# Two latent-attention transformer blocks followed by an mLSTM and HGRN block

A Trainium2 kernel in raw Bass, and a series of changes to it. Each change is traced through the code, then its result is given.

The sync engine streams weight items from HBM into three slots, and the Tensor engine multiplies them into eight PSUM banks that the Scalar and Vector engines empty. Each engine runs one long hand-written program, and counting semaphores such as `acc_ready`, `x_updated` and `hidden_b` order the engines against each other. In `mlstm` the Vector engine masks and weighs the decay matrices in `ml_decay`, and the Scalar engine applies `Exp` to them, over eight steps of head and direction. In `conv_ffn` 22 pairs pass through two buffer sets, each with its own `raw_b` and `acc_b`: `move` fills a set, `convolve` adds 16 taps, `gate` applies Silu, and `finish` writes the product to `arena`. `down_product` then reads `arena`, and `update` adds the gated result to `x`.

## The inputs

The reference program's inputs, by name, type and shape:

~~~text
x: float32 [1, 256, 1024]
c: float32 [1, 1024]
ctx: float32 [1, 256, 1024]
c_ctx: float32 [1024]
w_ada: float32 [2, 1024, 9216]
b_ada: float32 [2, 9216]
norm_w: float32 [2, 3, 1024]
w_ffn1_in: float32 [2, 1024, 5632]
w_ffn1_out: float32 [2, 2816, 1024]
w_ffn2_in: float32 [2, 1024, 5632]
w_ffn2_out: float32 [2, 2816, 1024]
w_in: float32 [2, 1024, 1952]
q_norm_w: float32 [2, 256]
kv_norm_w: float32 [2, 128]
w_uq: float32 [2, 256, 768]
w_ukv: float32 [2, 128, 1024]
conv_w: float32 [2, 3, 512]
w_out: float32 [2, 1024, 1024]
final_norm_w: float32 [1024]
c_2: float32 [1, 1024]
ctx_2: float32 [1, 256, 1024]
c_ctx_2: float32 [1024]
w_mod_2: float32 [1, 1024, 6144]
b_mod_2: float32 [1, 6144]
norm1_w_2: float32 [1, 1024]
w_in_2: float32 [1, 1024, 4624]
mlstm_gate_b_2: float32 [1, 16]
mlstm_conv_w_2: float32 [1, 3, 3, 1024]
mlstm_norm_w_2: float32 [1, 512]
hgrn_lb_logits_2: float32 [2, 2, 512]
hgrn_norm_w_2: float32 [1, 512]
w_out_2: float32 [1, 1024, 1024]
norm2_w_2: float32 [1, 1024]
w_up_2: float32 [1, 1024, 5632]
ffn_conv_w_2: float32 [1, 3, 3, 5632]
w_down_2: float32 [1, 2816, 1024]
final_norm_w_2: float32 [1024]
~~~

## The kernel

This version passes the check below. Parts that the changes do not touch are left out, as marked.

~~~python
from contextlib import ExitStack
import numpy as np
import concourse.bass as bass
from concourse import mybir
F32 = mybir.dt.float32
U32 = mybir.dt.uint32
ACT = mybir.ActivationFunctionType
ALU = mybir.AluOpType
AX_X = mybir.AxisListType.X
P = 128
D = 1024
KC = D // P
CTX, LAT = 256, 256
T = CTX + LAT
FF = 2816
FC = FF // P
DEPTH = 2
N_MOD, N_MOD_2 = 9, 6
HEADS, NOPE, ROPE, VD = 8, 64, 32, 64
QK = NOPE + ROPE
QR, KVR = 256, 128
CONV = 512
GRID = 64
ROWS = LAT // GRID
EPS = 1e-6
SCALE = QK ** -0.5
ITEM = 512
RING = 3
MH = 4
MSCALE = P ** -0.5
NEG = -1.0e30
def _columns(parts):
    at, where = 0, {}
    for name, n in parts:
        where[name] = (at, n)
        at += n
    return where, at
PARAMS, N_PARAMS = _columns(
# ... lines 39 to 44 left out
LEVELS = 7
CONSTS, N_CONSTS = _columns(
    [("ident", P), ("ones", P), ("sum_rows", 2), ("perm", P), ("cos", LAT), ("sin", LAT), ("eps", 1),
     ("level", (LEVELS + 1) * P), ("causal", 2 * P), ("row_of", 8 * P), ("col_of", 8 * 8)])
FFN_IN = FF // (ITEM // 2)
# ... lines 50 to 58 left out
N_USED = at
N_ITEMS = -(-at // RING) * RING
PROJECTIONS = {
# ... lines 62 to 64 left out
def build_program(nc, stream, x_in, ctx2_in, params_in, consts_in, out, until=None):
    with ExitStack() as stack:
        def sb(name, shape):
            return stack.enter_context(nc.sbuf_tensor(name, shape, F32))
# ... lines 69 to 82 left out
        bank = [stack.enter_context(nc.psum_tensor(f"bank{b}", [P, 512], F32)) for b in range(8)]
        sems = {}
        def sem(name):
            if name not in sems:
                sems[name] = stack.enter_context(nc.semaphore(name))
            return sems[name]
        def param(name, a=0, n=None):
            first, width = PARAMS[name]
            return params[:, first + a:first + a + (width - a if n is None else n)]
        def const(name, a=0, n=None, rows=P):
            first, width = CONSTS[name]
            return consts[0:rows, first + a:first + a + (width - a if n is None else n)]
        ident, ones = const("ident"), const("ones")
        def slot_of(item):
            return item % RING
# ... lines 98 to 101 left out
        SWIGLU = [f"ffn{n}{i}" for i in range(DEPTH) for n in (1, 2)]
        MIXERS = [f"mix{i}" for i in range(DEPTH)]
        UPDATES = [f"{s}{i}" for i in range(DEPTH) for s in ("ffn1", "mix", "ffn2")]
        BANKED = list(UPDATES) + ["mix_b", "ffn_b"]
        UPDATES += ["final1", "mix_b", "ffn_b"]
        NORMS = [(f"norm{n + 1}{i}", 3 * i + n, CTX if i == DEPTH - 1 and n == 2 else 0)
# ... lines 108 to 110 left out
        NORM_AT = {name: n for n, (name, _, _) in enumerate(NORMS)}
        UPDATED = {name: updates for name, updates, _ in NORMS}
        START = {name: t0 for name, _, t0 in NORMS}
        def normed(name, t0):
            return KC * sum(1 for n, (other, _, first) in enumerate(NORMS)
                            if n <= NORM_AT[name] and first <= t0 and not other.startswith("final"))
        class Chain:
            def __init__(self, engine, name):
                self.engine, self.sem, self.n = engine, sem(name), 0
            def mark(self, instruction):
                self.n += 1
                instruction.then_inc(self.sem, 1)
                return self.n
            def wait(self, n):
                self.engine.wait_ge(self.sem, n)
            def link(self, instruction):
                self.wait(self.mark(instruction))
# ... lines 128 to 135 left out
        SCORE_BANKS = (2, 4, 5)
# ... lines 137 to 160 left out
        floor_rows = [squares[0:MH, 2, CTX:], squares[0:MH, 1, LAT:]]
        u_cols = small[:, 0:2 * 4 * MH]
        bounds = small[:, 40:56].rearrange("p (k d c) -> p k d c", k=2, d=2)
        UNITS_B = [(name, c) for name in PROJECTIONS for c in range(4)]
        WIDE = ("ml_k", "hg_zf", "hg_zb")
        HG_STAGES = ["ctx0", "ctx1"] + list(range(LEVELS + 1)) + ["diagonal"]
        N_TAPS = 2 * 8
        UP_B = 2 * FFN_IN
        raw_b = [[arena[:, 24 + e, part * LAT:(part + 1) * LAT] for part in range(2)] for e in range(2)]
        acc_b = [[arena[:, 26 + e, part * LAT:(part + 1) * LAT] for part in range(2)] for e in range(2)]
        def lat_valid(direction, c):
            if direction == 0:
                return c * P, LAT
            return 0, (c + 1) * P
        def taps(rows, cols):
            for dy in (-1, 0, 1):
# ... lines 177 to 181 left out
        FOLLOWING = {0: "norm10", 1: "norm11", "b": "norm_a"}
        PREVIOUS = {1: (0, N_MOD * D // ITEM), "b": (1, N_MOD * D // ITEM)}
        def attention_units(t0):
            return [(hd, tc, CTX if tc * P < CTX else T) for hd in range(HEADS) for tc in range(t0 // P, T // P)]
        def h_scaled_before(name):
            return KC * sum(1 for n, (other, _, _) in enumerate(NORMS)
                            if n < NORM_AT[name] and not other.startswith("final"))
        def modulation(name, kc, which):
# ... lines 190 to 193 left out
            shift = KC * 3 * j + kc
            return scales[:, KC * j + kc, which:which + 1], mod[:, shift, which:which + 1]
        n_rounds = N_ITEMS // RING if until is None else -(-ITEMS["mod"] // RING)
        block = stack.enter_context(nc.Block())
        @block.sync
        def _(sp):
            sp.dma_start(params[:, :], params_in).then_inc(loaded, 16)
            sp.dma_start(consts[:, :], consts_in).then_inc(loaded, 16)
            sp.dma_start(x[:, :, :], x_in).then_inc(loaded, 16)
            for s in range(RING):
                sp.dma_start(slots[s][:, :, :], stream[s]).then_inc(item_full[s], 16)
            with sp.Fori(1, n_rounds) as i:
                for s in range(RING):
                    sp.wait_ge(item_begun, i * RING + (s + 2 - RING))
                    sp.dma_start(slots[s][:, :, :], stream[i * RING + s]).then_inc(item_full[s], 16)
            for s in range(RING):
                sp.wait_ge(item_full[s], 16 * n_rounds)
            if until is None:
                for part in range(2):
                    sp.wait_ge(x_updated, KC * (UPDATED["final2"]) + 4 * (part + 1))
                    sp.dma_start(out[:, 4 * part:4 * part + 4, :], x[:, 4 * part:4 * part + 4, CTX:])\
                        .then_inc(sem("stored"), 16)
                sp.wait_ge(sem("stored"), 32)
            else:
                sp.wait_ge(x_updated, KC * (3 * DEPTH + 1))
                sp.dma_start(out, x[:, :, CTX:]).then_inc(sem("stored"), 16)
                sp.wait_ge(sem("stored"), 16)
        @block.tensor
        def _(pe):
            def await_item(item, rounds=0):
                pe.wait_ge(item_full[item % RING], rounds * 16 + 16 * (item // RING + 1))
            def begins(product, when=True):
                if when:
                    product.then_inc(item_begun, 1)
                return product
            def conditioning(tag, first, n):
                if tag != 0:
                    pe.wait_ge(x_updated, KC * UPDATED[FOLLOWING[tag]])
                pe.sem_inc(sem(f"mod_turned{tag}"), 3)
                pe.wait_ge(sem(f"cond_ready{tag}"), 1)
                with pe.Fori(0, n // 3) as i:
                    for j in range(3):
                        await_item(first + j, i)
                        pe.wait_ge(sem(f"mod_row{tag}"), i * 3 + (j + 1))
                        for kc in range(KC):
                            g = 32 * (kc % 4)
                            last = begins(nc.tensor.matmul(bank[4 + j][g:g + 32, :], cond[:, kc, :],
                                                           slots[(first + j) % RING][:, kc, :], start=kc < 4,
                                                           stop=kc >= 4), kc == 0)
                        last.then_inc(sem(f"mod_sum{tag}"), 1)
                    for j in range(3):
                        pe.wait_ge(sem(f"mod_row{tag}"), i * 3 + (j + 4))
                        for q in range(4):
                            last = nc.tensor.matmul(bank[7][:, bass.ds(i * 24 + (8 * j + 2 * q), 2)],
                                                    mod_rows[:, j, q * P:(q + 1) * P], const("sum_rows"),
                                                    start=True, stop=True)
                        last.then_inc(sem(f"mod_turned{tag}"), 1)
# ... lines 251 to 261 left out
            def swiglu(name, norm, up, down):
                f, t0 = SWIGLU.index(name), START[norm]
                await_normed(norm, t0)
                def pairs(slot, item_in_stage):
                    for sub in range(2):
                        pe.wait_ge(sem("hidden_ready"), item_in_stage * 2 + (2 * FFN_IN * f + sub + 1))
                        for gv in range(2):
                            for kc in range(KC):
                                at = gv * (ITEM // 2) + sub * P
                                last = begins(nc.tensor.matmul(bank[2 * sub + gv][:, 0:T - t0], slots[slot][:, kc, at:at + P],
                                                               h[:, kc, t0:], start=kc == 0, stop=kc == KC - 1),
                                              sub == gv == kc == 0)
                        last.then_inc(sem("pair_ready"), 1)
                looped = FFN_IN // RING
                with pe.Fori(0, looped) as i:
                    for j in range(RING):
                        await_item(up + j, i)
# ... lines 279 to 284 left out
            def down_product(down, hidden, t0):
                for half in range(2):
                    for g in range(3):
                        item, chunks = down + 3 * half + g, min(KC, FC - KC * g)
                        await_item(item)
                        for q in range(4):
                            for kc in range(chunks):
                                last = begins(nc.tensor.matmul(bank[q if half else 4 + q][:, 0:T - t0],
                                                               slots[item % RING][:, kc, q * P:(q + 1) * P],
                                                               hidden[:, KC * g + kc, t0:], start=g == 0 and kc == 0,
                                                               stop=g == 2 and kc == chunks - 1), q == kc == 0)
                            if g == 2:
                                last.then_inc(sem("acc_ready"), 1)
# ... lines 298 to 452 left out
            def mlstm():
# ... lines 454 to 460 left out
                last.then_inc(sem("u_turned"), 1)
                pe.wait_ge(sem("u_cols"), 1)
                pe.wait_ge(sem("conv_silu"), 2)
                pe.wait_ge(sem("hg_out_moved"), MH)
                def maxima(n):
# ... lines 466 to 468 left out
                    nc.tensor.matmul(bank[2 + d][:, 0:LAT], const("row_of", hd * P, P, rows=MH), m_rows[d], start=True, stop=True)\
                        .then_inc(sem("ml_max"), 1)
                def scores(hd):
                    if hd:
                        pe.wait_ge(sem("ml_weighted"), 2 * hd)
                    for c in range(4):
                        last = nc.tensor.matmul(bank[c // 2][:, c % 2 * LAT:(c % 2 + 1) * LAT], k_ml[:, hd, c * P:(c + 1) * P],
# ... lines 476 to 480 left out
                for n in range(2 * MH):
                    hd, d = n // 2, n % 2
                    pe.wait_ge(sem("ml_weighted"), n + 1)
                    if n >= 2:
                        pe.wait_ge(sem("ml_num_moved"), n - 1)
# ... lines 486 to 515 left out
            def conv_ffn():
                await_normed("norm_b", CTX)
                def pairs(slot, item_in_stage):
                    for sub in range(2):
                        pe.wait_ge(sem("up_moved"), item_in_stage * 2 + (sub + 1))
                        for gv in range(2):
                            for kc in range(KC):
                                at = gv * (ITEM // 2) + sub * P
                                last = begins(nc.tensor.matmul(bank[2 * sub + gv][:, 0:LAT], slots[slot][:, kc, at:at + P],
                                                               h[:, kc, CTX:], start=kc == 0, stop=kc == KC - 1),
                                              sub == gv == kc == 0)
                        last.then_inc(sem("up_sum"), 1)
                pe.sem_inc(sem("up_moved"), 2)
                up = ITEMS["up"]
                looped = FFN_IN // RING
                with pe.Fori(0, looped) as i:
                    for j in range(RING):
                        await_item(up + j, i)
                        pairs((up + j) % RING, i * RING + j)
                for j in range(looped * RING, FFN_IN):
                    await_item(up + j)
                    pairs((up + j) % RING, j)
                pe.wait_ge(sem("hidden_b"), UP_B + 1)
                down_product(ITEMS["down"], arena, CTX)
            pe.wait_ge(loaded, 48)
            pe.sem_inc(sem("hidden_ready"), 2)
            for i in range(DEPTH):
                conditioning(i, ITEMS[f"ada{i}"], N_MOD * D // ITEM)
                norm_sum(f"norm1{i}")
                swiglu(f"ffn1{i}", f"norm1{i}", ITEMS[f"up1{i}"], ITEMS[f"down1{i}"])
                norm_sum(f"norm2{i}")
                mla_and_conv(i)
                norm_sum(f"norm3{i}")
                swiglu(f"ffn2{i}", f"norm3{i}", ITEMS[f"up2{i}"], ITEMS[f"down2{i}"])
            norm_sum("final1")
            if until is None:
                conditioning("b", ITEMS["mod"], N_MOD_2 * D // ITEM)
                norm_sum("norm_a")
# ... lines 554 to 560 left out
                conv_ffn()
                norm_sum("final2")
        @block.scalar
        def _(act):
            def conditioning(tag, name, n):
                act.sem_inc(sem(f"mod_row{tag}"), 3)
                act.wait_ge(sem(f"cond_zero"), 1)
                if tag != 0:
                    act.wait_ge(sem(f"mod_turned{PREVIOUS[tag][0]}"), PREVIOUS[tag][1] + 3)
                nc.scalar.activation(cond[:, :, 0:2], param(name).rearrange("p (k c) -> p k c", c=2), ACT.Silu)\
                    .then_inc(sem(f"cond_ready{tag}"), 1)
                with act.Fori(0, n // 3) as i:
                    for j in range(3):
                        act.wait_ge(sem(f"mod_sum{tag}"), i * 3 + (j + 1))
                        act.wait_ge(sem(f"mod_turned{tag}"), i * 3 + (j + 1))
                        nc.scalar.activation(mod_rows[:, j, :], bank[4 + j][:, :], ACT.Copy).then_inc(sem(f"mod_row{tag}"), 1)
            def norm(name):
                n, t0, u = NORM_AT[name], START[name], UPDATED[name]
                for kc in range(KC):
                    if KC * u + kc >= 0 and u > 0:
                        act.wait_ge(x_updated, KC * (u - 1) + kc + 1)
                    if KC * n + kc >= 4:
                        act.wait_ge(sem("square_used"), KC * n + kc - 3)
# ... lines 584 to 587 left out
                if name.startswith("final") or t0:
                    return
                which = 1
                for kc in range(KC):
# ... lines 592 to 597 left out
                def pairs(item_in_stage):
                    for sub in range(2):
                        act.wait_ge(sem("pair_ready"), item_in_stage * 2 + (2 * FFN_IN * f + sub + 1))
                        nc.scalar.activation(arena[:, item_in_stage * 2 + sub, t0:], bank[2 * sub][:, 0:T - t0], ACT.Silu)\
                            .then_inc(sem("silu_ready"), 1)
# ... lines 603 to 692 left out
            def hgrn():
                for n, stage in enumerate(HG_STAGES):
                    q, k = hg_factor[n % 2]
                    if stage in ("ctx0", "ctx1"):
# ... lines 697 to 700 left out
                        for hd in range(MH):
                            total = decay[d][:, hd, CTX - 1:CTX] if d == 0 else decay[d][:, hd, 0:1]
                            last = nc.scalar.activation(k[:, hd, :], decay[d][:, hd, 0:CTX], ACT.Exp, bias=total, scale=-1.0)
                            own.mark(last) if hd < MH - 1 else None
                        own.wait(own.n)
                        last.then_inc(sem("hg_exp"), 1)
                    elif stage != "diagonal":
                        act.wait_ge(sem("hg_differences"), n - 1)
                        nc.scalar.activation(hg_factors[n % 2], hg_factors[n % 2], ACT.Exp).then_inc(sem("hg_exp"), 1)
                for hd in range(MH):
                    act.wait_ge(sem("hg_product"), 2)
                    if hd >= 2:
                        act.wait_ge(sem("hg_out_sum"), hd - 1)
                    nc.scalar.activation(hg_ctx_scores[:, hd % 2, :], bank[hd][:, :], ACT.Copy).then_inc(sem("hg_ctx_moved"), 1)
                for hd in range(MH):
                    act.wait_ge(sem("hg_out_sum"), hd + 1)
                    nc.scalar.activation(hg_out[:, hd, :], bank[4 + hd][:, 0:LAT], ACT.Copy).then_inc(sem("hg_out_moved"), 1)
            def mlstm():
                for n in range(2 * MH):
                    hd, d = n // 2, n % 2
                    act.wait_ge(sem("ml_masked"), n + 1)
                    open_chunk = (2, P, LAT) if d == 0 else (3, 0, P)
                    for c, a, b in ((0, 0, LAT), (1, 0, LAT), open_chunk):
                        u = u_cols[:, MH * (4 * d + c) + hd:MH * (4 * d + c) + hd + 1]
                        nc.scalar.activation(ml_decay[d][:, c, a:b], bank[2 + d][:, a:b], ACT.Exp, bias=u, scale=-1.0)\
                            .then_inc(sem("ml_open"), 1)
                    for c in range(2):
                        block_ = ml_decay[d][:, 2 + c, c * P:(c + 1) * P]
                        last = nc.scalar.activation(block_, block_, ACT.Exp)
                        if c == 0:
                            own.mark(last)
                    own.wait(own.n)
                    last.then_inc(sem("ml_decayed"), 1)
                    if n >= 1:
                        num_out(n - 1)
                num_out(2 * MH - 1)
                for d in range(2):
                    nc.scalar.activation(ml_floor[:, d * LAT:(d + 1) * LAT], floor_rows[d], ACT.Exp).then_inc(sem("ml_floor"), 1)
            def num_out(n):
                act.wait_ge(sem("ml_num_sum"), n + 1)
                nc.scalar.activation(ml_num[:, n // 2, n % 2 * LAT:(n % 2 + 1) * LAT], bank[4 + n % 2][:, 0:LAT], ACT.Copy)\
                    .then_inc(sem("ml_num_moved"), 1)
            def head_norms():
                for j in range(8):
                    if j < MH:
                        act.wait_ge(sem("ml_out"), j + 1)
                    source = ml_out[:, j, :] if j < MH else hg_out[:, j - MH, :]
                    nc.scalar.activation(out_squares[:, j, :], source, ACT.Square).then_inc(sem("out_square"), 1)
                act.wait_ge(sem("out_norm_sum"), 1)
                nc.scalar.activation(out_rms, bank[4][0:8, 0:LAT], ACT.Sqrt, bias=const("eps", rows=8), scale=1.0 / P)\
                    .then_inc(sem("out_rms"), 1)
            def conv_ffn():
                def move(sub, p, first=False):
                    act.wait_ge(sem("up_sum"), p + 1)
                    if not first:
                        act.wait_ge(sem("hidden_b"), p)
                    for part in range(2):
                        own_sum = bank[2 * sub + part][:, 0:LAT]
                        nc.scalar.activation(raw_b[sub][part], own_sum, ACT.Copy).then_inc(sem("up_copied"), 1)
                        centre = params[:, bass.ds(p + (PARAMS["ffn_conv"][0] + 4 * 2 * FC + part * FC), 1)]
                        last = nc.scalar.activation(acc_b[sub][part], own_sum, ACT.Copy, scale=centre)
                        if part == 0:
                            last.then_inc(sem("up_copied"), 1)
                    last.then_inc(sem("up_moved"), 1)
                def gate(sub, p):
                    act.wait_ge(sem("tap"), p * N_TAPS + N_TAPS)
                    nc.scalar.activation(acc_b[sub][0], acc_b[sub][0], ACT.Silu).then_inc(sem("gate_b"), 1)
                move(0, 0, True)
                with act.Fori(0, (UP_B - 2) // 2) as i:
                    for sub in (1, 0):
                        p = i * 2 + (1 if sub else 2)
                        move(sub, p)
                        gate(1 - sub, i * 2 + (0 if sub else 1))
                move(1, UP_B - 1)
                gate(0, UP_B - 2)
                gate(1, UP_B - 1)
            act.wait_ge(loaded, 48)
            for i in range(DEPTH):
# ... lines 779 to 785 left out
            norm("final1")
            if until is None:
                conditioning("b", "c2", N_MOD_2 * D // ITEM)
                act.wait_ge(sem("ctx2_loaded"), 16)
# ... lines 790 to 795 left out
                conv_ffn()
                norm("final2")
        @block.vector
        def _(dve):
            own = Chain(dve, "vector_own")
            def conditioning(tag, n, bias, norms, halves):
                dve.wait_ge(sem(f"mod_turned{tag}"), n + 3)
                chunks = n * ITEM // P
                own.link(nc.vector.tensor_tensor(mod[:, 0:chunks, :], bank[7][:, 0:2 * chunks].rearrange("p (n c) -> p n c", c=2),
                                                 param(bias).unsqueeze(2).broadcast_to([P, chunks, 2]), ALU.add))
                for j, (name, first) in enumerate(norms):
                    last = nc.vector.scalar_tensor_tensor(scales[:, KC * j:KC * (j + 1), :], mod[:, first:first + KC, :], 1.0,
                                                          param(*name).unsqueeze(2).broadcast_to([P, KC, 2]), ALU.add, ALU.mult)
                    own.mark(last)
                for j, (first, factor) in enumerate(halves):
                    own.mark(nc.vector.tensor_scalar(gates[:, KC * j:KC * (j + 1), :], mod[:, first:first + KC, :], factor, None, ALU.mult))
                own.wait(own.n)
                nc.vector.memset(small[:, 63:64], 0.0).then_inc(sem("mod_ready"), 1)
            def norm(name):
# ... lines 815 to 817 left out
                if name.startswith("final"):
                    weight = "final1" if name == "final1" else "final2"
                    for kc in range(KC):
                        nc.vector.scalar_tensor_tensor(x[:, kc, t0:], x[:, kc, t0:], param(weight, kc, 1), rinv[:, t0:],
                                                       ALU.mult, ALU.mult).then_inc(x_updated, 1)
                    return
                for kc in range(KC + 1):
# ... lines 825 to 833 left out
                def pairs(item_in_stage):
                    for sub in range(2):
                        dve.wait_ge(sem("silu_ready"), item_in_stage * 2 + (2 * FFN_IN * f + sub + 1))
                        hidden = arena[:, item_in_stage * 2 + sub, t0:]
                        nc.vector.tensor_tensor(hidden, hidden, bank[2 * sub + 1][:, 0:T - t0], ALU.mult)\
                            .then_inc(sem("hidden_ready"), 1)
# ... lines 840 to 845 left out
            def update(name, t0, gate):
                before = KC * BANKED.index(name)
                for kc in range(KC):
                    dve.wait_ge(sem("acc_ready"), before + kc + 1)
                    acc = bank[kc - 4 if kc >= 4 else 4 + kc]
                    for start, which in ((0, 1), (CTX, 0)):
                        if start >= t0:
                            last = nc.vector.scalar_tensor_tensor(x[:, kc, start:start + CTX], acc[:, start - t0:start - t0 + CTX],
                                                                  gate(kc)[:, which:which + 1], x[:, kc, start:start + CTX],
                                                                  ALU.mult, ALU.add)
                    last.then_inc(x_updated, 1)
            def mla_and_conv(i):
                tag, t0 = MIXERS[i], CTX if i == DEPTH - 1 else 0
# ... lines 859 to 893 left out
                R = slice(NOPE, QK)
# ... lines 895 to 906 left out
                for n in range(len(units) + 3):
# ... lines 908 to 915 left out
                    if 0 <= m < len(units):
# ... lines 917 to 919 left out
                        nc.vector.tensor_scalar(probs[:, m % 3, 0:keys], probs[:, m % 3, 0:keys], small[:, 16 + m % 4:17 + m % 4],
                                                None, ALU.mult).then_inc(sem(f"prob{tag}"), 1)
                    m = n - 3
                    if 0 <= m < len(units):
# ... lines 924 to 966 left out
                    def weight(tap, c):
                        return param("qk_conv", KC * tap + 4 * group + c, 1)
# ... lines 969 to 984 left out
            def hgrn():
# ... lines 986 to 990 left out
                for d in range(2):
                    for c in range(4):
                        dve.wait_ge(sem("log_decay"), 4 * d + c + 1)
                        for s in range(2):
                            part = decay[d][:, c, s * CTX:(s + 1) * CTX]
                            part = part[:, ::-1] if d else part
                            nc.vector.tensor_tensor_scan(part, part, part, 0.0, ALU.add, ALU.bypass).then_inc(sem("decay_summed"), 1)
                dve.wait_ge(sem("decay_summed"), 16)
                dve.wait_ge(sem("qk_conv"), 8)
                own.wait(own.n)
                def blocks(a, size):
                    return a.rearrange("p h (n two b) -> p h n two b", two=2, b=size)
# ... lines 1003 to 1039 left out
                def place(n):
                    stage = HG_STAGES[n]
                    dve.wait_ge(sem("hg_product"), n + 1)
                    for c in range(2):
# ... lines 1044 to 1046 left out
                        else:
                            level = LEVELS if stage == "diagonal" else stage
                            mask = const("level", level * P, P).bitcast(U32).unsqueeze(1).broadcast_to([P, MH, P])
                            last = nc.vector.copy_predicated(hg_scores[:, :, c, c * P:(c + 1) * P], mask, scores)
                        if c == 0:
                            own.mark(last)
# ... lines 1053 to 1066 left out
            def mlstm():
                dve.wait_ge(sem("u_turned"), 1)
                nc.vector.tensor_copy(u_cols, bank[2][:, 0:2 * 4 * MH]).then_inc(sem("u_cols"), 1)
                dve.wait_ge(sem("u_cols"), 1)
                def mask(n):
                    hd, d = n // 2, n % 2
                    dve.wait_ge(sem("ml_max"), n + 1)
                    for c in range(2):
                        u = u_cols[:, MH * (4 * d + 2 + c) + hd:MH * (4 * d + 2 + c) + hd + 1]
                        last = nc.vector.scalar_tensor_tensor(ml_decay[d][:, 2 + c, c * P:(c + 1) * P], const("causal", d * P, P), u,
                                                              bank[2 + d][:, c * P:(c + 1) * P], ALU.add, ALU.subtract)
                        if c == 0:
                            own.mark(last)
                    own.wait(own.n)
                    last.then_inc(sem("ml_masked"), 1)
                def weigh(n):
                    hd, d = n // 2, n % 2
                    dve.wait_ge(sem("ml_score"), hd + 1)
                    dve.wait_ge(sem("ml_decayed"), n + 1)
                    if n >= 2:
                        dve.wait_ge(sem("ml_num_sum"), n - 1)
                    own.mark(nc.vector.scalar_tensor_tensor(ml_weight[d][:, 0:2, :], bank[0][:, :].rearrange("p (c t) -> p c t", c=2), MSCALE,
                                                            ml_decay[d][:, 0:2, :], ALU.mult, ALU.mult))
                    for c in range(2):
                        a, b = lat_valid(d, c)
                        last = nc.vector.scalar_tensor_tensor(ml_weight[d][:, 2 + c, a:b], bank[1][:, c * LAT + a:c * LAT + b], MSCALE,
                                                              ml_decay[d][:, 2 + c, a:b], ALU.mult, ALU.mult)
                        if c == 0:
                            own.mark(last)
                    own.wait(own.n)
                    last.then_inc(sem("ml_weighted"), 1)
                mask(0)
                for n in range(2 * MH):
                    if n + 1 < 2 * MH:
                        mask(n + 1)
                    weigh(n)
                dve.wait_ge(sem("ml_num_sum"), 2 * MH)
                for d in range(2):
                    own.mark(nc.vector.tensor_copy(ml_den[:, d * LAT:(d + 1) * LAT], bank[6 + d][0:MH, 0:LAT]))
                own.wait(own.n)
                own.link(nc.vector.scalar_tensor_tensor(ml_den, ml_den, -1.0, ml_den, ALU.mult, ALU.max))
                dve.wait_ge(sem("ml_floor"), 2)
                own.link(nc.vector.tensor_tensor(ml_den, ml_den, ml_floor, ALU.max))
                nc.vector.reciprocal(ml_den, ml_den).then_inc(sem("ml_den_ready"), 1)
                dve.wait_ge(sem("ml_num_moved"), 2 * MH)
                for hd in range(MH):
                    dve.wait_ge(sem("ml_den_spread"), hd + 1)
                    own.link(nc.vector.tensor_tensor(ml_num[:, hd, :], ml_num[:, hd, :], bank[hd][:, :], ALU.mult))
                    nc.vector.tensor_tensor(ml_out[:, hd, :], ml_num[:, hd, 0:LAT], ml_num[:, hd, LAT:], ALU.add).then_inc(sem("ml_out"), 1)
            def head_norms():
# ... lines 1117 to 1126 left out
            def conv_ffn():
                def convolve(sub, p):
                    k = 0
                    dve.wait_ge(sem("up_moved"), p + 3)
                    for tap, (ro, co), (ri, ci) in taps(ROWS, GRID):
                        for part in range(2):
                            raw = raw_b[sub][part].rearrange("p (r c) -> p r c", c=GRID)
                            acc = acc_b[sub][part].rearrange("p (r c) -> p r c", c=GRID)
                            w = params[:, bass.ds(p + (PARAMS["ffn_conv"][0] + tap * 2 * FC + part * FC), 1)]
                            if k >= 2:
                                dve.wait_ge(sem("tap"), p * N_TAPS + (k - 1))
                            last = nc.vector.scalar_tensor_tensor(acc[:, ro, co], raw[:, ri, ci], w, acc[:, ro, co], ALU.mult, ALU.add)
                            last.then_inc(sem("tap"), 1)
                            k += 1
                def finish(sub, p):
                    dve.wait_ge(sem("gate_b"), p + 1)
                    nc.vector.tensor_tensor(arena[:, p, CTX:], acc_b[sub][0], acc_b[sub][1], ALU.mult).then_inc(sem("hidden_b"), 1)
                dve.sem_inc(sem("hidden_b"), 1)
                convolve(0, 0)
                with dve.Fori(0, (UP_B - 2) // 2) as i:
                    for sub in (1, 0):
                        convolve(sub, i * 2 + (1 if sub else 2))
                        finish(1 - sub, i * 2 + (0 if sub else 1))
                convolve(1, UP_B - 1)
                finish(0, UP_B - 2)
                finish(1, UP_B - 1)
            dve.wait_ge(loaded, 48)
            nc.vector.memset(cond[:, :, :], 0.0).then_inc(sem("cond_zero"), 1)
            for i in range(DEPTH):
                t0 = CTX if i == DEPTH - 1 else 0
                conditioning(i, N_MOD * D // ITEM, f"b_ada{i}",
                             [((f"norm{i}", KC * j, KC), KC * (3 * j + 1)) for j in range(3)],
                             [(KC * (3 * j + 2), 1.0 if j == 1 else 0.5) for j in range(3)])
# ... lines 1160 to 1169 left out
            norm("final1")
            if until is None:
                conditioning("b", N_MOD_2 * D // ITEM, "b_mod", [(("norm_a",), KC), (("norm_b",), 4 * KC)],
                             [(2 * KC, 1.0), (5 * KC, 1.0)])
# ... lines 1174 to 1183 left out
                update("ffn_b", CTX, gate(1))
                norm("final2")
        @block.gpsimd
        def _(pool):
            for i in range(DEPTH):
                tag = MIXERS[i]
                pool.wait_ge(sem(f"roped{tag}"), 1)
                nc.gpsimd.tensor_copy(k_heads[NOPE:QK, :, :], q_heads[NOPE:QK, HEADS, :].unsqueeze(1).broadcast_to([ROPE, HEADS, T]))\
                    .then_inc(sem(f"key_rope{tag}"), 1)
            if until is None:
                pool.wait_ge(x_updated, KC * UPDATED["norm_a"])
                pool.dma_start(x[:, :, 0:CTX], ctx2_in).then_inc(sem("ctx2_loaded"), 16)
                pool.wait_ge(sem("ctx2_loaded"), 16)
def columns(v):
    v = np.asarray(v)
    return v.reshape(-1, P).T
def lay_params(a):
    out = np.zeros((P, N_PARAMS), np.float32)
    def put(name, value, rows=P):
        first, width = PARAMS[name]
        out[0:rows, first:first + value.shape[1]] = value
    for i in range(DEPTH):
        put(f"norm{i}", columns(a["norm_w"][i].reshape(-1)))
        put(f"b_ada{i}", columns(a["b_ada"][i]))
        put(f"q_norm{i}", columns(a["q_norm_w"][i]))
        put(f"kv_norm{i}", columns(a["kv_norm_w"][i]))
        put(f"conv{i}", columns(a["conv_w"][i].reshape(-1)))
    put("final1", columns(a["final_norm_w"]))
    put("c1", np.stack([columns(a["c"][0]), columns(a["c_ctx"])], 2).reshape(P, -1))
    put("c2", np.stack([columns(a["c_2"][0]), columns(a["c_ctx_2"])], 2).reshape(P, -1))
    put("b_mod", columns(a["b_mod_2"][0]))
    put("norm_a", columns(a["norm1_w_2"][0]))
    put("norm_b", columns(a["norm2_w_2"][0]))
    gate_b = np.zeros((P, 1), np.float32)
    w_gate = np.zeros((KC, P, P), np.float32)
    g0 = 4 * MH * P
    for j in range(4):
        gate_b[32 * j:32 * j + MH, 0] = a["mlstm_gate_b_2"][0, MH * j:MH * (j + 1)]
        w_gate[:, :, 32 * j:32 * j + MH] = a["w_in_2"][0][:, g0 + MH * j:g0 + MH * (j + 1)].reshape(KC, P, MH)
    put("gate_b", gate_b)
    put("w_gate", w_gate.transpose(1, 0, 2).reshape(P, -1))
    put("qk_conv", columns(a["mlstm_conv_w_2"][0].reshape(-1)))
    put("ml_norm", columns(a["mlstm_norm_w_2"][0]))
    put("lb", columns(a["hgrn_lb_logits_2"].reshape(-1)))
    put("hg_norm", columns(a["hgrn_norm_w_2"][0]))
    put("ffn_conv", columns(a["ffn_conv_w_2"][0].reshape(-1)))
    put("final2", columns(a["final_norm_w_2"]))
    return out
def lay_consts():
    out = np.zeros((P, N_CONSTS), np.float32)
    def put(name, value, first_row=0):
        first, _ = CONSTS[name]
        out[first_row:first_row + value.shape[0], first:first + value.shape[1]] = value
    put("ident", np.eye(P, dtype=np.float32))
    put("ones", np.ones((P, P), np.float32))
    put("sum_rows", (np.arange(P)[:, None] % 32 == np.arange(2)[None, :]).astype(np.float32))
    put("eps", np.full((P, 1), EPS, np.float32))
    axis, half = ROPE // 2, ROPE // 4
    inv = np.float32(10000.0) ** (-np.arange(0, axis, 2, dtype=np.float32) / np.float32(axis))
    t = np.arange(LAT)
    angle = np.concatenate([np.outer(inv, (t // GRID).astype(np.float32))] * 2
                           + [np.outer(inv, (t % GRID).astype(np.float32))] * 2)
    put("cos", np.cos(angle), NOPE)
    put("sin", np.sin(angle), NOPE)
    perm = np.zeros((P, P), np.float32)
    for d in range(ROPE):
        low = d % axis < half
        perm[NOPE + (d + half if low else d - half), NOPE + d] = -1.0 if low else 1.0
    put("perm", perm)
    s, t = np.arange(P)[:, None], np.arange(P)[None, :]
    for j in range(LEVELS):
        put_at = (s >> (j + 1) == t >> (j + 1)) & (s >> j != t >> j)
        out[:, CONSTS["level"][0] + j * P:CONSTS["level"][0] + (j + 1) * P] = put_at
    out[:, CONSTS["level"][0] + LEVELS * P:CONSTS["level"][0] + (LEVELS + 1) * P] = s == t
    put("causal", np.concatenate([np.where(s <= t, 0.0, NEG), np.where(s >= t, 0.0, NEG)], 1).astype(np.float32))
    for j in range(8):
        out[j, CONSTS["row_of"][0] + j * P:CONSTS["row_of"][0] + (j + 1) * P] = 1.0
        out[:, CONSTS["col_of"][0] + 8 * j + j] = 1.0
    return out
def lay_stream(a):
    out = np.zeros((N_ITEMS, P, KC, ITEM), np.float32)
    def rows(w):
        return w.reshape(-1, P, w.shape[1]).transpose(1, 0, 2)
    def by_columns(first, w):
        for j in range(-(-w.shape[1] // ITEM)):
            part = rows(w[:, j * ITEM:(j + 1) * ITEM])
            out[first + j, :, 0:part.shape[1], 0:part.shape[2]] = part
    def gate_and_value(first, w):
        for j in range(FFN_IN):
            out[first + j, :, :, 0:ITEM // 2] = rows(w[:, j * ITEM // 2:(j + 1) * ITEM // 2])
            out[first + j, :, :, ITEM // 2:] = rows(w[:, FF + j * ITEM // 2:FF + (j + 1) * ITEM // 2])
    def down(first, w):
        for half in range(2):
            for g in range(3):
                part = rows(w[g * KC * P:(g + 1) * KC * P, half * ITEM:(half + 1) * ITEM])
                out[first + 3 * half + g, :, 0:part.shape[1], :] = part
    for i in range(DEPTH):
        by_columns(ITEMS[f"ada{i}"], a["w_ada"][i])
        gate_and_value(ITEMS[f"up1{i}"], a["w_ffn1_in"][i])
        down(ITEMS[f"down1{i}"], a["w_ffn1_out"][i])
        w = a["w_in"][i]
        latents = np.zeros((D, ITEM), np.float32)
        latents[:, 0:QR + KVR] = w[:, 0:QR + KVR]
        latents[:, QR + KVR + NOPE:QR + KVR + QK] = w[:, QR + KVR:QR + KVR + ROPE]
        by_columns(ITEMS[f"in{i}"], latents)
        by_columns(ITEMS[f"in{i}"] + 1, w[:, QR + KVR + ROPE:])
        flat = out[ITEMS[f"uqkv{i}"]].reshape(P, KC * ITEM)
        flat[:, 0:2 * HEADS * QK] = rows(a["w_uq"][i]).reshape(P, -1)
        flat[:, 2 * HEADS * QK:2 * HEADS * QK + HEADS * (NOPE + VD)] = a["w_ukv"][i]
        by_columns(ITEMS[f"out{i}"], a["w_out"][i])
        gate_and_value(ITEMS[f"up2{i}"], a["w_ffn2_in"][i])
        down(ITEMS[f"down2{i}"], a["w_ffn2_out"][i])
    by_columns(ITEMS["mod"], a["w_mod_2"][0])
    w, width = a["w_in_2"][0], MH * P
    hg = 4 * width + 4 * MH
    for j, first in enumerate(PROJECTIONS.values()):
        by_columns(ITEMS["in"] + j, w[:, first(width, hg):first(width, hg) + width])
    by_columns(ITEMS["out"], a["w_out_2"][0])
    gate_and_value(ITEMS["up"], a["w_up_2"][0])
    down(ITEMS["down"], a["w_down_2"][0])
    return out
def feature_major(a):
    return np.ascontiguousarray(a.T.reshape(KC, P, -1).transpose(1, 0, 2))
def lay_out(a):
    return {
        "stream": lay_stream(a),
        "x_in": feature_major(np.concatenate([a["ctx"][0], a["x"][0]], 0)),
        "ctx2_in": feature_major(a["ctx_2"][0]),
        "params_in": lay_params(a),
        "consts_in": lay_consts(),
    }
def kernel(**inputs):
    import concourse.bacc as bacc
    from concourse.bass_utils import run_bass_kernel_spmd
    nc = bacc.Bacc("TRN2", target_bir_lowering=False, num_devices=1)
    arrays = lay_out({k: np.asarray(v) for k, v in inputs.items()})
    args = [nc.dram_tensor(n, v.shape, F32, kind="ExternalInput").ap() for n, v in arrays.items()]
    out = nc.dram_tensor("out", (P, KC, LAT), F32, kind="ExternalOutput").ap()
    build_program(nc, *args, out)
    result = run_bass_kernel_spmd(nc, [arrays], core_ids=[0])
    out = result.results[0]["out"]
    return np.ascontiguousarray(out.transpose(1, 0, 2).reshape(D, LAT).T)[None]
~~~

## The check

Each version is built for the chip and then run in the instruction-level simulator with its race detector on. The run must end, and the outputs must be finite and agree with the reference within bounds. A version can fail by a data race (a PSUM bank conflict among them), a semaphore race, a deadlock, NaN or inf, wrong values, a read of memory that it has not written, or a refusal by the build. The simulator fills memory that was never written with NaN and refuses most reads of bytes that still belong to an earlier tile.

## Change 1, to the kernel above

~~~diff
--- before.py
+++ after.py
@@ -535,7 +535,7 @@
                 for j in range(looped * RING, FFN_IN):
                     await_item(up + j)
                     pairs((up + j) % RING, j)
-                pe.wait_ge(sem("hidden_b"), UP_B + 1)
+                pe.wait_ge(sem("hidden_b"), UP_B)
                 down_product(ITEMS["down"], arena, CTX)
             pe.wait_ge(loaded, 48)
             pe.sem_inc(sem("hidden_ready"), 2)
@@ -753,7 +753,7 @@
                 def move(sub, p, first=False):
                     act.wait_ge(sem("up_sum"), p + 1)
                     if not first:
-                        act.wait_ge(sem("hidden_b"), p)
+                        act.wait_ge(sem("hidden_b"), p - 1)
                     for part in range(2):
                         own_sum = bank[2 * sub + part][:, 0:LAT]
                         nc.scalar.activation(raw_b[sub][part], own_sum, ACT.Copy).then_inc(sem("up_copied"), 1)
@@ -1141,7 +1141,6 @@
                 def finish(sub, p):
                     dve.wait_ge(sem("gate_b"), p + 1)
                     nc.vector.tensor_tensor(arena[:, p, CTX:], acc_b[sub][0], acc_b[sub][1], ALU.mult).then_inc(sem("hidden_b"), 1)
-                dve.sem_inc(sem("hidden_b"), 1)
                 convolve(0, 0)
                 with dve.Fori(0, (UP_B - 2) // 2) as i:
                     for sub in (1, 0):
@@ -1304,22 +1303,24 @@
     return out
 def feature_major(a):
     return np.ascontiguousarray(a.T.reshape(KC, P, -1).transpose(1, 0, 2))
-def lay_out(a):
-    return {
+def build(inputs, until=None):
+    import concourse.bacc as bacc
+    a = {k: np.asarray(v) for k, v in inputs.items()}
+    nc = bacc.Bacc("TRN2", target_bir_lowering=False, num_devices=1)
+    arrays = {
         "stream": lay_stream(a),
         "x_in": feature_major(np.concatenate([a["ctx"][0], a["x"][0]], 0)),
         "ctx2_in": feature_major(a["ctx_2"][0]),
         "params_in": lay_params(a),
         "consts_in": lay_consts(),
     }
-def kernel(**inputs):
-    import concourse.bacc as bacc
-    from concourse.bass_utils import run_bass_kernel_spmd
-    nc = bacc.Bacc("TRN2", target_bir_lowering=False, num_devices=1)
-    arrays = lay_out({k: np.asarray(v) for k, v in inputs.items()})
     args = [nc.dram_tensor(n, v.shape, F32, kind="ExternalInput").ap() for n, v in arrays.items()]
     out = nc.dram_tensor("out", (P, KC, LAT), F32, kind="ExternalOutput").ap()
-    build_program(nc, *args, out)
+    build_program(nc, *args, out, until)
+    return nc, arrays
+def kernel(**inputs):
+    from concourse.bass_utils import run_bass_kernel_spmd
+    nc, arrays = build(inputs)
     result = run_bass_kernel_spmd(nc, [arrays], core_ids=[0])
     out = result.results[0]["out"]
     return np.ascontiguousarray(out.transpose(1, 0, 2).reshape(D, LAT).T)[None]
~~~

The change drops the Vector engine's opening increment of `hidden_b`, lowers both waits on it by one, and moves the host set-up into `build`. Two things are to be checked: whether `move(1, 1)`, whose wait on `hidden_b` is now for zero, is still ordered after earlier users of `raw_b[1]` and `acc_b[1]`, and whether `hidden_b` at `UP_B` means every `finish` has written `arena`.

The count of 1 that `move(1, 1)` waited for came from `dve.sem_inc(sem("hidden_b"), 1)`. That is a sequencer operation, and the Trainium skill's PSUM page says that such an operation waits for earlier instructions to be dispatched, not to complete. By itself it showed no earlier Vector instruction on `arena` to be complete. The order comes from `act.wait_ge(sem("up_sum"), p + 1)`, here 2: the Tensor engine passes `await_normed("norm_b", CTX)` before it multiplies `h[:, kc, CTX:]` for pairs 0 and 1. `move(0, 0, True)` rests on the same semaphore at 1 and nothing else. From p = 2 on, `hidden_b` at `p - 1` counts finishes 0 to p - 2, so `acc_b[sub]` has been read.

`UP_B` is 22. The loop makes 10 trips with two `finish` calls each, for pairs 0 to 19, and two more calls follow for 20 and 21. Each adds one from its `tensor_tensor`, so 22 is reached only when `arena[:, 21, CTX:]` is written. `kernel` passes `until` as None through `build`, so the rest of the program is unchanged.

Verdict: it passes the check.

Result: the version passed the check.

## Change 2, to the kernel above

~~~diff
--- before.py
+++ after.py
@@ -724,6 +724,7 @@
                         u = u_cols[:, MH * (4 * d + c) + hd:MH * (4 * d + c) + hd + 1]
                         nc.scalar.activation(ml_decay[d][:, c, a:b], bank[2 + d][:, a:b], ACT.Exp, bias=u, scale=-1.0)\
                             .then_inc(sem("ml_open"), 1)
+                    act.wait_ge(sem("ml_masked"), n + 1)
                     for c in range(2):
                         block_ = ml_decay[d][:, 2 + c, c * P:(c + 1) * P]
                         last = nc.scalar.activation(block_, block_, ACT.Exp)
@@ -1095,10 +1096,8 @@
                             own.mark(last)
                     own.wait(own.n)
                     last.then_inc(sem("ml_weighted"), 1)
-                mask(0)
                 for n in range(2 * MH):
-                    if n + 1 < 2 * MH:
-                        mask(n + 1)
+                    mask(n)
                     weigh(n)
                 dve.wait_ge(sem("ml_num_sum"), 2 * MH)
                 for d in range(2):
~~~

The change runs `mask(n)` directly before `weigh(n)` instead of one step ahead, and adds a second `ml_masked` wait on the Scalar engine. Two things are to be checked: whether the waits on `ml_max`, `ml_masked`, `ml_decayed` and `ml_weighted` form no cycle in the new order, and whether `mask(n)` writes `ml_decay[d]` only after `weigh(n - 2)` has read it.

`mask(n)` waits for `ml_max` at n + 1. In the kernel above it ran before `weigh(n - 1)`, so the Tensor engine reached that count with `ml_masked` at n and `ml_weighted` at n - 1. Here they stand at n and n. `mask(n)` raises `ml_masked` to n + 1; the Scalar engine's step n needs that and raises `ml_decayed` to n + 1 before `num_out(n - 1)`; `weigh(n)` then raises `ml_weighted` to n + 1. Its `ml_num_sum` wait is for n - 1, a product whose weights `weigh(n - 2)` finished. Each wait looks back, so no circle closes. The added wait repeats the value already passed at the head of the step.

`mask(n)` and `weigh(n - 2)` share d. Between them stands `weigh(n - 1)`, which waits for `ml_decayed` at n. The Scalar engine raises that only after `ml_masked` is n, which `mask(n - 1)` sets from behind `weigh(n - 2)` in VectorE's strict FIFO queue, as the Trainium skill's PSUM page states. The reads of `ml_decay[d]` are over before `mask(n)` starts.

Verdict: it passes the check.

Result: the version passed the check.

## Change 3, on top of change 2

~~~diff
--- before.py
+++ after.py
@@ -724,7 +724,6 @@
                         u = u_cols[:, MH * (4 * d + c) + hd:MH * (4 * d + c) + hd + 1]
                         nc.scalar.activation(ml_decay[d][:, c, a:b], bank[2 + d][:, a:b], ACT.Exp, bias=u, scale=-1.0)\
                             .then_inc(sem("ml_open"), 1)
-                    act.wait_ge(sem("ml_masked"), n + 1)
                     for c in range(2):
                         block_ = ml_decay[d][:, 2 + c, c * P:(c + 1) * P]
                         last = nc.scalar.activation(block_, block_, ACT.Exp)
~~~

The change removes the Scalar engine's second wait on `ml_masked`, the one before the in-place `Exp` of `block_`. Two things are to be checked: whether the `ml_masked` wait at the head of each `n` orders that `Exp` after both writes of `mask(n)`, and whether `mask(n)` placed directly before `weigh(n)` leaves the waits on `ml_max`, `ml_masked` and `ml_decayed` free of a cycle.

`mask(n)` writes `ml_decay[d][:, 2, 0:128]` and then `ml_decay[d][:, 3, 128:256]`, and the second write carries `last.then_inc(sem("ml_masked"), 1)`. VectorE's queue is strict FIFO by the Trainium skill's PSUM page, so n + 1 stands behind both. The Scalar engine's step n opens with `act.wait_ge(sem("ml_masked"), n + 1)`, ahead of all its `Exp` calls, and the removed wait asked for that same value of a rising count. The three calls in between write chunks 0, 1 and `(2, P, LAT)` or `(3, 0, P)`, which are disjoint from the two blocks. The in-place `Exp` therefore reads what `mask(n)` wrote.

`mask(n)` needs `ml_max` at n + 1. The kernel above ran it before `weigh(n - 1)`, so the Tensor engine reaches that count with `ml_weighted` at n - 1; here it is n. Then `ml_masked` n + 1 frees step n, step n raises `ml_decayed` to n + 1, and `weigh(n)` follows. `num_out(n - 1)` comes after that increment and needs no weights later than those of `weigh(n - 1)`. The chain runs forward for all eight n.

Verdict: it passes the check.

Result: the version passed the check.

## Change 4, to the kernel above

~~~diff
--- before.py
+++ after.py
@@ -535,7 +535,7 @@
                 for j in range(looped * RING, FFN_IN):
                     await_item(up + j)
                     pairs((up + j) % RING, j)
-                pe.wait_ge(sem("hidden_b"), UP_B + 1)
+                pe.wait_ge(sem("hidden_b"), UP_B)
                 down_product(ITEMS["down"], arena, CTX)
             pe.wait_ge(loaded, 48)
             pe.sem_inc(sem("hidden_ready"), 2)
~~~

The change lowers the Tensor engine's wait on `hidden_b` before `down_product` from `UP_B + 1` to `UP_B`. Two things are to be checked: whether `hidden_b` at `UP_B`, with the opening `dve.sem_inc` counted, means the last `finish` has written `arena[:, UP_B - 1, CTX:]`, and whether the `down_product` matmuls into `bank[0]` to `bank[3]` follow the last reads by `move`.

`UP_B` is 22. `dve.sem_inc(sem("hidden_b"), 1)` gives the first count, and each `finish` adds one, so 22 stands for 21 finishes: pairs 0 to 20. `finish(1, UP_B - 1)`, which waits for `gate_b` at 22 and writes `arena[:, 21, CTX:]`, adds the 23rd count. The Tensor engine's wait can pass while that write is still outstanding.

For the banks, `move` reads `bank[0]` to `bank[3]`. `finish(0, 20)` stands behind `convolve(1, 21)`, which waits for `up_moved` at 24, the opening 2 plus all 22 moves. `hidden_b` at 22 therefore follows the last read, and the second half of `down_product` may write those banks.

The first place decides. In `down_product`, half 0, g = 2 has `min(KC, FC - KC * g)` = 6 chunks, and kc = 5 reads `hidden[:, 21, t0:]` with t0 = CTX. For q = 0 that matmul goes to `bank[4]` with `stop` set. No semaphore orders its read of `arena` after the write by the last `finish`, so it can multiply old data: a data race.

Verdict: it fails with a data race.

Result: the version failed with a data race.

~~~text
RaceCondition: Single-core race (core 0)
READ(arena) without proper synchronization with prior op WRITE(arena) which is DVE instruction #1340, but this READ is only synchronized with DVE instructions through #1339.
Prior Instruction I-8433 : DVE TensorTensor wait:S[gate_b]>=22 out=[dt.float32@arena_set+11008:[[22528, 128], [1, 256]]] in=[dt.float32@arena_set+13824:[[22528, 128], [1, 256]], dt.float32@arena_set+14080:[[22528, 128], [1, 256]]] op=AluOpType.mult  update:S[hidden_b]++1
Current Instruction I-4393 :  PE Matmult out=[dt.float32@bank4_set:[[512, 128], [1, 256]]] in=[dt.float32@arena_set+11008:[[22528, 128], [1, 256]], dt.float32@slot1_set+2560:[[4096, 128], [1, 128]]] start_tensor_calc=False stop_tensor_calc=True tile_size=(128, 128) tile_position=(0, 0)  update:S[acc_ready]++1
~~~

## Change 5, on top of change 1

~~~diff
--- before.py
+++ after.py
@@ -535,7 +535,7 @@
                 for j in range(looped * RING, FFN_IN):
                     await_item(up + j)
                     pairs((up + j) % RING, j)
-                pe.wait_ge(sem("hidden_b"), UP_B)
+                pe.wait_ge(sem("hidden_b"), UP_B + 1)
                 down_product(ITEMS["down"], arena, CTX)
             pe.wait_ge(loaded, 48)
             pe.sem_inc(sem("hidden_ready"), 2)
@@ -753,7 +753,7 @@
                 def move(sub, p, first=False):
                     act.wait_ge(sem("up_sum"), p + 1)
                     if not first:
-                        act.wait_ge(sem("hidden_b"), p - 1)
+                        act.wait_ge(sem("hidden_b"), p)
                     for part in range(2):
                         own_sum = bank[2 * sub + part][:, 0:LAT]
                         nc.scalar.activation(raw_b[sub][part], own_sum, ACT.Copy).then_inc(sem("up_copied"), 1)
@@ -1141,6 +1141,7 @@
                 def finish(sub, p):
                     dve.wait_ge(sem("gate_b"), p + 1)
                     nc.vector.tensor_tensor(arena[:, p, CTX:], acc_b[sub][0], acc_b[sub][1], ALU.mult).then_inc(sem("hidden_b"), 1)
+                dve.sem_inc(sem("hidden_b"), 1)
                 convolve(0, 0)
                 with dve.Fori(0, (UP_B - 2) // 2) as i:
                     for sub in (1, 0):
~~~

The change puts back the Vector engine's opening increment of `hidden_b` and raises both waits on that semaphore by one. Two things are to be checked: whether `hidden_b` at `p` in `move` means `finish` has read `acc_b[sub]` for pair `p - 2` and is reachable at `p = 1`, and whether `UP_B + 1` equals the full count of `hidden_b` before `down_product`.

`dve.sem_inc(sem("hidden_b"), 1)` stands ahead of `convolve(0, 0)` and of that call's wait on `up_moved`, so the count reaches 1 without any move, and `move(1, 1)` passes its wait for 1. For p of 2 or more, `hidden_b` at p is the opening 1 plus p - 1 finishes, pairs 0 to p - 2. `finish(sub, p - 2)` has then read `acc_b[sub]`, and its `gate_b` wait lies behind the 16 taps that read `raw_b[sub]`. That count is reachable: the Vector engine runs `convolve` for pair p - 1 before `finish` for p - 2, which needs `up_moved` at p + 2, that is, moves 0 to p - 1. The Scalar engine issues those moves and `gate` for p - 2 before `move` for p.

Before `down_product` the Tensor engine waits for `UP_B + 1`, 23. The loop's 10 trips give finishes 0 to 19, and two calls after it give 20 and 21: 22 in all, plus the opening 1. 23 is therefore the full count, reached only when `arena[:, 21, CTX:]` is written, and nothing more is asked for.

Verdict: it passes the check.

Result: the version passed the check.
